# A change to a kernel

A Trainium2 kernel in Tile for eight cores. Each change is traced through the code before it is run; then its result is given, and at the end why.

## The inputs

From the reference program:

~~~python
D_MODEL = 2048
BATCH = 1
SEQ = 512
DEPTH = 1
N_MIXERS = 3
EPS = 1e-6
GLA_HEADS = 4
GLA_DK = D_MODEL // 2
GLA_DV = D_MODEL
GLA_HK = GLA_DK // GLA_HEADS
GLA_HV = GLA_DV // GLA_HEADS
GLA_RANK = 16
GLA_TAU = 16.0
GLA_CHUNK = 64
GLA_IN = 2 * GLA_DK + 2 * GLA_DV + GLA_RANK
POOL_WINDOWS = (2, 4, 8, 16)
POOL_GROUPS = 4
POOL_GW = D_MODEL // POOL_GROUPS
DIFF_HEADS = 8
DIFF_HD = D_MODEL // DIFF_HEADS // 2
DIFF_VD = 2 * DIFF_HD
Q_BLOCK = 128
REL_BUCKETS = 32
REL_MAX_DIST = 128
FFN_HIDDEN = ((8 * D_MODEL + 3 * 256 - 1) // (3 * 256)) * 256
N_GLA = (DEPTH + 2) // N_MIXERS
N_POOL = (DEPTH + 1) // N_MIXERS
N_DIFF = DEPTH // N_MIXERS
kernel_name = "hybrid_gla_pool_diffattn_trunk"
_drawn_inputs = setup_float32
def setup_float32(seed: int = 0) -> dict:
    key = jax.random.key(0)
    ks = jax.random.split(key, 20)
    D = D_MODEL
    nrm = jax.random.normal
    out_scale = (2 * DEPTH) ** -0.5
    return {
        "x": nrm(ks[0], (BATCH, SEQ, D), jnp.float32),
        "norm_g": 1.0 + 0.02 * nrm(ks[1], (DEPTH, 2, D), jnp.float32),
        "gla_w_in": nrm(ks[2], (N_GLA, D, GLA_IN), jnp.float32) * D ** -0.5,
        "gla_w_a2": nrm(ks[3], (N_GLA, GLA_RANK, GLA_DK), jnp.float32) * GLA_RANK ** -0.5,
        "gla_b_a": 0.1 * nrm(ks[4], (N_GLA, GLA_DK), jnp.float32),
        "gla_g_norm": 1.0 + 0.02 * nrm(ks[5], (N_GLA, GLA_HV), jnp.float32),
        "gla_w_out": nrm(ks[6], (N_GLA, GLA_DV, D), jnp.float32) * GLA_DV ** -0.5 * out_scale,
        "pool_w": nrm(ks[7], (N_POOL, POOL_GROUPS, POOL_GW, POOL_GW), jnp.float32) * POOL_GW ** -0.5,
        "pool_scale": 1.0 + 0.1 * nrm(ks[8], (N_POOL, D), jnp.float32),
        "diff_w_in": nrm(ks[9], (N_DIFF, D, 3 * D), jnp.float32) * D ** -0.5,
        "diff_q_gain": 1.0 + 0.02 * nrm(ks[10], (N_DIFF, DIFF_HD), jnp.float32),
        "diff_k_gain": 1.0 + 0.02 * nrm(ks[11], (N_DIFF, DIFF_HD), jnp.float32),
        "diff_lambda": 0.1 * nrm(ks[12], (N_DIFF, 4, DIFF_HD), jnp.float32),
        "diff_sub_gain": 1.0 + 0.02 * nrm(ks[13], (N_DIFF, DIFF_VD), jnp.float32),
        "diff_w_out": nrm(ks[14], (N_DIFF, D, D), jnp.float32) * D ** -0.5 * out_scale,
        "rel_bias": 0.5 * nrm(ks[15], (REL_BUCKETS, 2 * DIFF_HEADS), jnp.float32),
        "ffn_w_gu": nrm(ks[16], (DEPTH, D, 2 * FFN_HIDDEN), jnp.float32) * D ** -0.5,
        "ffn_w_down": nrm(ks[17], (DEPTH, FFN_HIDDEN, D), jnp.float32) * FFN_HIDDEN ** -0.5 * out_scale,
    }
def setup_float32(seed=0):
    import zlib
    import numpy as np
    out = dict(_drawn_inputs(seed))
    spreads = {}
    factors = {'norm_g': 2.774, 'gla_b_a': 3.188, 'gla_g_norm': 6.643}
    for name, (base, spread) in spreads.items():
        noise = np.random.default_rng([zlib.crc32(name.encode()), seed]).standard_normal(out[name].shape)
        drawn = base * np.exp(spread * noise) if base else spread * noise
        out[name] = __import__('jax').numpy.asarray(drawn.astype(out[name].dtype))
    for name, factor in factors.items():
        out[name] = (out[name] * factor).astype(out[name].dtype)
    return out
def setup_inputs():
    return {k: jnp.asarray(v).astype(jnp.bfloat16) for k, v in setup_float32(0).items()}
~~~

## The kernel

This version passes the check below.

~~~python
import numpy as np
import concourse.bass as bass
from concourse import mybir
from concourse.replica_groups import get_hbm_peer
BF = mybir.dt.bfloat16
F32 = mybir.dt.float32
U8 = mybir.dt.uint8
ACT = mybir.ActivationFunctionType
ALU = mybir.AluOpType
ENG = mybir.EngineType
GROUPS = [list(range(8))]
EPS = 1e-6
D = 2048
KT = 16
FH = 5632
LEVELS = (128, 64, 32, 16)
REP = "R p f -> S p R f"
def input_shard_spec():
    return {
        "x": (None, "hbm", None),
    }
def _masks():
    s = np.arange(128)[:, None]
    t = np.arange(128)[None, :]
    m = np.zeros((128, 4, 128), np.uint8)
    for i, c in enumerate((64, 32, 16)):
        m[:, i, :] = (s // (2 * c) == t // (2 * c)) & (s % (2 * c) < c) & (t % (2 * c) >= c)
    m[:, 3, :] = (s // 16 == t // 16) & (s <= t)
    return m
def kernel(tc, ins, outs):
    nc = tc.nc
    x = ins["x"][0]
    w_in = ins["gla_w_in"][0]
    out = outs[0][0]
    perm = tc.sbuf_pool(name="perm", bufs=1)
    psum = tc.psum_pool(name="psum", bufs=1)
    order = tc.manual_schedule()
    with perm as pp, psum as ps, order:
        def mm(shape=(128, 512), dt=F32, name="mm"):
            return ps.tile(list(shape), dt, name=name, tag="mm", bufs=6)
        def sm(shape, dt, name):
            return ps.tile(shape, dt, name=name, tag="sm", bufs=2)
        recent = []
        def load(out_, in_, depth=None):
            d = nc.sync.dma_start(out=out_, in_=in_)
            if depth is not None and len(recent) >= depth:
                after(d, recent[-depth])
            recent.append(d)
            return d
        def after(a, b):
            tc.add_manual_dep(a.ins, b.ins.name,
                              mybir.DependencyInfo(mybir.DependencyClass.Sync, mybir.DependencyReason.DATA),
                              reason="dma order")
        with tc.sbuf_pool(name="ph1", bufs=1) as p1:
            xn = [p1.tile([128, 1024], BF, name=f"xn{j}", tag="kb2", bufs=4) for j in range(4)]
            rows = p1.tile([16, 128], BF, name="rows")
            def xload(j):
                c, i = divmod(j, 2)
                eng = nc.scalar if j == 2 else nc.sync
                eng.dma_start(out=xn[j][:], in_=x[i * 128:(i + 1) * 128, c * 1024:(c + 1) * 1024])
            xload(0)
            xload(1)
            identf = pp.tile([128, 128], F32, name="identf")
            identb = pp.tile([128, 128], BF, name="identb")
            onesf = pp.tile([128, 256], F32, name="onesf")
            nc.scalar.dma_start(out=rows[0:16, :], in_=ins["norm_g"][0, 0, :].rearrange("(k p) -> k p", p=128))
            nc.gpsimd.memset(onesf[:, 0:128], 1.0)
            nc.gpsimd.affine_select(out=identf[:], in_=onesf[:, 0:128], pattern=[[-1, 128]], compare_op=ALU.is_equal,
                                    fill=0.0, base=0, channel_multiplier=1)
            xload(2)
            warm = pp.tile([128, 512], BF, name="warm")
            nc.vector.memset(warm[:], 0.0)
            nc.vector.tensor_copy(identb[:], identf[:])
            pid = nc.sync.partition_id()
            h = nc.sync.snap(pid // 2)
            pidg = nc.gpsimd.partition_id()
            half = nc.gpsimd.snap(pidg % 2)
            peer = nc.gpsimd.snap((pidg + 1) % 2 + (pidg // 2) * 2)
            onesb = pp.tile([128, 128], BF, name="onesb")
            mhalf = pp.tile([128, 2], F32, name="mhalf")
            masks = pp.tile([128, 4, 128], U8, name="masks")
            cols = pp.tile([128, 16], F32, name="cols")
            colp = pp.tile([128, 8], F32, name="colp")
            wo = pp.tile([128, KT, 256], BF, name="wo")
            gub0 = pp.tile([128, KT, 448], BF, name="gub0")
            gua = pp.tile([128, KT, 2, 256], BF, name="gua")
            xr = pp.tile([128, 2, 2, 256], BF, name="xr")
            x1h = pp.tile([128, 2, 2, 256], BF, name="x1h")
            oT = [[pp.tile([128, 8, 256], BF, name=f"oT{i}{c}") for c in range(2)] for i in range(2)]
            h2 = [[pp.tile([128, 8, 256], BF, name=f"h2_{i}{b}") for b in range(2)] for i in range(2)]
            sg = [pp.tile([128, 8, 2], F32, name=f"sg{i}") for i in range(2)]
            xT = p1.tile([128, KT, 256], BF, name="xT")
            wk = p1.tile([128, KT, 256], BF, name="wk")
            wq = p1.tile([128, KT, 256], BF, name="wq")
            wv = p1.tile([128, KT, 512], BF, name="wv")
            wr = p1.tile([128, KT, 512], BF, name="wr")
            wa = p1.tile([128, KT, 16], BF, name="wa")
            wa2 = p1.tile([16, 256], BF, name="wa2")
            rowp = p1.tile([8, 128], BF, name="rowp")
            xs = p1.tile([128, 512], BF, name="xs")
            S_rx = p1.tile([128, 1024], BF, name="S_rx")
            shared = [S_rx[:], xr[:]] + [t[:] for g in oT for t in g] + [t[:] for g in h2 for t in g] + [t[:] for t in sg]
            entry = tc.collective(replica_groups=GROUPS, shared_outs=shared, sems=10)
            cc = entry.__enter__()
            mkt = nc.inline_tensor(_masks(), name="c_masks")
            wiv = w_in.rearrange("(k p) c -> p k c", p=128)
            def wload(dst, base, n, parts):
                s = KT // parts
                for j in range(parts):
                    load(dst[:, j * s:(j + 1) * s, :], wiv[:, j * s:(j + 1) * s, bass.ds(base, n)])
            for q in range(4):
                load(wk[:, 4 * q:4 * q + 4, :], wiv[:, 4 * q:4 * q + 4, bass.ds(h * 256 + 1024, 256)])
                if q == 0:
                    xload(3)
            load(wa[:], wiv[:, :, 6144:6160])
            for b in range(2):
                nc.sync.dma_start(out=rowp[b:b + 1, :], in_=ins["norm_g"][0, 1:2, bass.ds(b * 1024 + pid * 128, 128)])
            nc.sync.dma_start(out=rowp[2:4, :], in_=ins["gla_b_a"][0, bass.ds(h * 256, 256)].rearrange("(k p) -> k p", p=128))
            nc.sync.dma_start(out=rowp[4:8, :], in_=ins["gla_g_norm"][0, :].rearrange("(k p) -> k p", p=128))
            nc.sync.dma_start(out=wa2[:], in_=ins["gla_w_a2"][0, :, bass.ds(h * 256, 256)])
            wload(wv, h * 512 + 2048, 512, 8)
            wload(wq, h * 256, 256, 2)
            for c in range(2):
                for j in range(2):
                    load(wr[:, 8 * j:8 * j + 8, c * 256:(c + 1) * 256],
                         wiv[:, 8 * j:8 * j + 8, bass.ds(h * 512 + 4096 + c * 256, 256)])
                if c == 0:
                    nc.sync.dma_start(out=masks[:], in_=mkt[:, :, :])
            wov = ins["gla_w_out"][0].rearrange("(k p) c -> p k c", p=128)
            guv = ins["ffn_w_gu"][0].rearrange("(k p) c -> p k c", p=128)
            def guload(js, first=None):
                for j in js:
                    for g in range(2):
                        ks = slice(4 * j, 4 * j + 4)
                        d = load(gua[:, ks, g, :], guv[:, ks, bass.ds(pid * 704 + g * FH, 256)], 4)
                        if first is not None:
                            after(d, first)
                            first = None
            def gbload(dst, g, js, first=None):
                for j in js:
                    ks = slice(4 * j, 4 * j + 4)
                    d = load(dst[:, ks, :], guv[:, ks, bass.ds(pid * 704 + g * FH + 256, 448)], 3)
                    if first is not None:
                        after(d, first)
                        first = None
            def load_rest(first):
                for j in range(2):
                    for b in range(2):
                        d = load(wo[:, 8 * j:8 * j + 8, b * 128:(b + 1) * 128],
                             wov[:, 8 * j:8 * j + 8, bass.ds(b * 1024 + pid * 128, 128)], 3)
                        if j == 0 and b == 1:
                            after(d, first)
                guload(range(2))
            nc.vector.memset(onesb[:], 1.0)
            nc.gpsimd.memset(onesf[:, 128:256], 1.0)
            nc.gpsimd.memset(mhalf[:], -0.5)
            scT = [p1.tile([128, 128], BF, name=f"scT{i}") for i in range(2)]
            for i in range(2):
                nc.gpsimd.memset(scT[i][:], 0.0)
            pw = mm(name="pw")
            for _ in range(5):
                nc.tensor.matmul(pw[:], warm[:, 0:128], warm[:], start=True, stop=True)
            E = p1.tile([128, 8, 512], BF, name="E")
            ssq = p1.tile([128, 4], F32, name="ssq")
            rstd = p1.tile([128, 2], F32, name="rstd")
            def square(j):
                nc.scalar.activation(E[:, 2 * j:2 * j + 2, :].rearrange("p a b -> p (a b)"), xn[j][:], ACT.Square,
                                     scale=D ** -0.5, accum_out=ssq[:, j:j + 1])
            def flip(j):
                c, i = divmod(j, 2)
                pt = [mm((128, n, 128), BF, "pt") for n in (5, 3)]
                for k in range(8):
                    nc.tensor.transpose(pt[k // 5][:, k % 5, :], xn[j][:, k * 128:(k + 1) * 128], identb[:])
                nc.vector.tensor_tensor(xT[:, 8 * c:8 * c + 5, i * 128:(i + 1) * 128], pt[0][:],
                                        cols[:, 8 * c:8 * c + 5].unsqueeze(2).to_broadcast([128, 5, 128]), ALU.mult)
                for k in range(5, 8):
                    nc.scalar.activation(xT[:, 8 * c + k, i * 128:(i + 1) * 128], pt[1][:, k - 5, :], ACT.Copy,
                                         scale=cols[:, 8 * c + k:8 * c + k + 1])
            def key(j, k0):
                for k in range(k0, k0 + 4):
                    nc.tensor.matmul(pk[j][:], wk[:, k, j * 128:(j + 1) * 128], xT[:, k, :],
                                     start=(k == 0), stop=(k == KT - 1))
            pc = sm([128, 16], BF, "pc")
            nc.tensor.transpose(pc[:], rows[:], identb[0:16, 0:16])
            nc.vector.tensor_copy(cols[:, 0:16], pc[:])
            square(0)
            flip(0)
            flip(1)
            flip(2)
            pk = [mm((128, 256), F32, "pk") for _ in range(2)]
            key(0, 0)
            key(1, 0)
            flip(3)
            square(1)
            square(2)
            nc.vector.scalar_tensor_tensor(E[:, 6:8, :].rearrange("p a b -> p (a b)"), xn[3][:], 1.0 / D, xn[3][:],
                                           ALU.mult, ALU.mult, accum_out=ssq[:, 3:4])
            for q in range(1, 4):
                for j in range(2):
                    key(j, 4 * q)
            nc.vector.tensor_tensor(rstd[:], ssq[:, 0:2], ssq[:, 2:4], ALU.add)
            nc.vector.tensor_scalar(rstd[:], rstd[:], EPS, None, ALU.add)
            nc.gpsimd.tensor_tensor(rstd[:], rstd[:], mhalf[:, 0:2], ALU.pow)
            for b in range(2):
                for i in range(2):
                    at = i * 256 + b * 128
                    nc.gpsimd.tensor_copy(xs[:, at:at + 128], xn[2 * b + i][:, bass.ds(peer * 128, 128)])
                    nc.gpsimd.tensor_copy(xr[:, i, bass.ds(half, 1), b * 128:b * 128 + 128].rearrange("p o c -> p (o c)"),
                                          xn[2 * b + i][:, bass.ds(pidg * 128, 128)])
            for arm in tc.SwitchCoreId([ENG.Pool], n=128):
                nbr = get_hbm_peer(arm.pa)
                for i in range(2):
                    cc.remote_dma(xr[:, i, arm.logical % 2, :], xs[:, i * 256:(i + 1) * 256], remote_sem=cc.sems[8],
                                  pid=nbr.peer_pid, routing_id=nbr.peer_routing_id, dma_engine_mask=nbr.peer_dma_mask)
            cc.wait_inc(cc.sems[8], 32, acquire=[xr[:]])
            xf = p1.tile([128, 2, 2, 2, 128], BF, name="xf")
            quads = [[(t, c) for t in range(4) for c in range(4)] for _ in range(2)]
            def flip_x(i, n):
                xv = xr[:].rearrange("p i u (b q c) -> p i (u b) q c", b=2, c=32)
                xo = xf[:].rearrange("p i u b (q t) -> p i (u b) q t", t=32)
                for _ in range(min(n, len(quads[i]))):
                    t, c = quads[i].pop(0)
                    nc.vector.transpose(out=xo[32 * c:32 * c + 32, i, :, t, :], in_=xv[32 * t:32 * t + 32, i, :, c, :])
            S_own = p1.tile([128, 1024], BF, name="S_own", tag="kb2", bufs=4)
            nc.gpsimd.memset(S_own[:], 0.0)
            dg = p1.tile([128, 2, 2, 128], BF, name="dg")
            rbc = p1.tile([128, 256], F32, name="rbc")
            pa = sm([128, 2, 16], F32, "pa")
            for i in range(2):
                for k in range(KT):
                    nc.tensor.matmul(pa[:, i, :], xT[:, k, i * 128:(i + 1) * 128], wa[:, k, :],
                                     start=(k == 0), stop=(k == KT - 1))
            alt = p1.tile([128, 2, 16], BF, name="alt")
            for i in range(2):
                nc.vector.tensor_scalar(alt[:, i, :], pa[:, i, :], rstd[:, i:i + 1], None, ALU.mult)
            def jit(t):
                return t.rearrange("p (i j t) -> p j i t", i=2, j=2)
            def role(t, c, u):
                return t.rearrange("p (J u c) -> p J u c", u=2, c=c)[:, :, u, :]
            kb = p1.tile([128, 512], BF, name="kb")
            qb = p1.tile([128, 512], BF, name="qb")
            vb = p1.tile([128, 2, 512], BF, name="vb", tag="kb2", bufs=4)
            QK = [p1.tile([128, 512], BF, name=f"QK{li}") for li in range(4)]
            Qd = p1.tile([128, 512], BF, name="Qd")
            Kd = p1.tile([128, 512], BF, name="Kd")
            qin = p1.tile([128, 512], BF, name="qin")
            kdec = p1.tile([128, 512], BF, name="kdec")
            pz = [sm([128, 256], F32, "pz") for _ in range(2)]
            za = p1.tile([128, 2, 256], F32, name="za")
            t1 = p1.tile([128, 2, 256], F32, name="t1")
            bS = p1.tile([128, 2, 256], F32, name="bS")
            blast = p1.tile([128, 2], F32, name="blast")
            bflat = bS[:].rearrange("p j t -> p (j t)")
            def value(i, k0, k1):
                for k in range(k0, k1):
                    nc.tensor.matmul(pv[i][:], xT[:, k, i * 128:(i + 1) * 128], wv[:, k, :],
                                     start=(k == 0), stop=(k == KT - 1))
            def value_out(i):
                nc.scalar.activation(vb[:, i, :], pv[i][:], ACT.Copy, scale=rstd[:, i:i + 1])
            pv = [mm(name="pv") for _ in range(2)]
            value(0, 0, 2)
            value(1, 0, 2)
            pal = sm([16, 256], BF, "pal")
            for i in range(2):
                nc.tensor.transpose(pal[:, i * 128:(i + 1) * 128], alt[:, i, :], identb[:])
            alr = p1.tile([16, 256], BF, name="alr")
            nc.vector.tensor_copy(alr[:], pal[:])
            pc2 = sm([128, 8], BF, "pc2")
            nc.tensor.transpose(pc2[:], rowp[:], identb[0:8, 0:8])
            nc.vector.tensor_copy(colp[:], pc2[:])
            value(0, 2, 4)
            for j in range(2):
                nc.tensor.matmul(pz[j][:], wa2[:, j * 128:(j + 1) * 128], alr[:], start=True, stop=True)
            for j in range(2):
                nc.vector.tensor_scalar(t1[:, 1 - j, :], pz[1 - j][:], colp[:, 3 - j:4 - j], 0.0, ALU.add, ALU.min)
                nc.scalar.activation(za[:, j, :], pz[j][:], ACT.Abs, bias=colp[:, 2 + j:3 + j])
            nc.scalar.activation(za[:], za[:], ACT.Exp, scale=-1.0)
            nc.scalar.activation(za[:], za[:], ACT.Ln, bias=1.0)
            dum = p1.tile([128, 1], F32, name="dum")
            nc.scalar.activation(dum[:], onesf[:, 0:1], ACT.Exp)
            for i in range(2):
                nc.vector.tensor_scalar(dg[:, 0, i, :], identf[:], rstd[:, i:i + 1], None, ALU.mult)
                nc.vector.scalar_tensor_tensor(dg[:, 1, i, :], identf[:], rstd[:, i:i + 1], dg[:, 0, i, :],
                                               ALU.mult, ALU.subtract)
            value(1, 2, 4)
            for k in (4, 6):
                value(0, k, k + 2)
                value(1, k, k + 2)
            prb = mm((128, 256), F32, "prb")
            for e in range(2):
                nc.tensor.matmul(prb[:], onesb[:], dg[:, e, :, :], start=(e == 0), stop=(e == 1))
            nc.vector.tensor_copy(rbc[:], prb[:])
            nc.vector.scalar_tensor_tensor(t1[:], t1[:], -160.0, za[:], ALU.max, ALU.subtract)
            for j in range(2):
                nc.vector.tensor_tensor_scan(bS[:, j, :], onesf[:], t1[:, j, :], 0.0, ALU.mult, ALU.add)
            nc.vector.tensor_scalar(blast[:], bS[:, :, 255], 1.0 / 16, None, ALU.mult)
            for j in range(2):
                nc.vector.tensor_tensor(jit(kb[:])[:, j, :, :], pk[j][:].rearrange("p (i t) -> p i t", i=2),
                                        rbc[:].rearrange("p (i t) -> p i t", i=2), ALU.mult)
            for k in range(8, KT, 2):
                value(0, k, k + 2)
                value(1, k, k + 2)
            def fac(n, src, scale):
                nc.scalar.activation(jit(E[:, n, :]), src.rearrange("p (j i t) -> p j i t", j=2, i=2), ACT.Exp, scale=scale)
            for j in range(2):
                nc.scalar.activation(jit(E[:, 7, :])[:, j, :, :], bS[:, j, :].rearrange("p (i t) -> p i t", i=2), ACT.Exp,
                                     scale=-1.0 / 16, bias=blast[:, j:j + 1])
            nc.vector.tensor_tensor(kdec[:], kb[:], E[:, 7, :], ALU.mult)
            dl = p1.tile([128, 512], F32, name="dl", tag="dl", bufs=3)
            bv = bflat.rearrange("p (J c) -> p J c", c=16)
            nc.vector.tensor_tensor(dl[:].rearrange("p (J c) -> p J c", c=16), bv,
                                    bv[:, :, 7:8].to_broadcast([128, 32, 16]), ALU.subtract)
            value_out(0)
            value_out(1)
            fac(4, dl[:], 1.0 / 16)
            fac(5, dl[:], -1.0 / 16)
            def level(li, pool=True):
                c = LEVELS[li]
                dl = p1.tile([128, 512], F32, name="dl", tag="dl", bufs=3)
                bv = bflat.rearrange("p (J u c) -> p J u c", u=2, c=c)
                dv = dl[:].rearrange("p (J u c) -> p J u c", u=2, c=c)
                nJ = 256 // c
                ref = bv[:, :, 0, c - 1:c].to_broadcast([128, nJ, c])
                nc.vector.tensor_tensor(dv[:, :, 0, :], ref, bv[:, :, 0, :], ALU.subtract)
                d = nc.vector.tensor_tensor(dv[:, :, 1, :], bv[:, :, 1, :], ref, ALU.subtract)
                fac(li, dl[:], 1.0 / 16)
                if pool:
                    key_role(li)
                return d
            def key_role(li):
                c = LEVELS[li]
                if li:
                    nc.gpsimd.tensor_tensor(role(QK[li][:], c, 0), role(kb[:], c, 0), role(E[:, li, :], c, 0), ALU.mult)
                else:
                    nc.gpsimd.tensor_tensor(QK[0][:, 0:256], kb[:, 0:256], E[:, 0, 0:256], ALU.mult)
            def query(pq, i, j, k0=0, k1=KT):
                for k in range(k0, k1):
                    nc.tensor.matmul(pq[:, j, :], wq[:, k, j * 128:(j + 1) * 128], xT[:, k, i * 128:(i + 1) * 128],
                                     start=(k == 0), stop=(k == KT - 1))
            def query_ev(i, pq):
                sl = slice(i * 256, (i + 1) * 256)
                d = nc.vector.scalar_tensor_tensor(
                    qb[:, sl].rearrange("p (j t) -> p j t", j=2), pq[:], 1.0 / 16,
                    rbc[:, i * 128:(i + 1) * 128].unsqueeze(1).to_broadcast([128, 2, 128]), ALU.mult, ALU.mult)
                nc.vector.tensor_tensor(Qd[:, sl], qb[:, sl], E[:, 4, sl], ALU.mult)
                for li in (3, 2, 1):
                    c = LEVELS[li]
                    nc.vector.tensor_tensor(role(QK[li][:, sl], c, 1), role(qb[:, sl], c, 1),
                                            role(E[:, li, sl], c, 1), ALU.mult)
                return d
            def query_in(i):
                sl = slice(i * 256, (i + 1) * 256)
                if i == 1:
                    nc.vector.tensor_tensor(QK[0][:, sl], qb[:, sl], E[:, 0, sl], ALU.mult)
                nc.vector.tensor_tensor(qin[:, sl], qb[:, sl], E[:, 6, sl], ALU.mult)
            rg = [p1.tile([128, 512], BF, name=f"rg{i}") for i in range(2)]
            def gate(i, v0, v1, hooks=()):
                n = v1 - v0
                pr = mm((128, n, 128), F32, "pr")
                for v in range(v0, v1):
                    for k in range(KT):
                        nc.tensor.matmul(pr[:, v - v0, :], wr[:, k, v * 128:(v + 1) * 128], xT[:, k, i * 128:(i + 1) * 128],
                                         start=(k == 0), stop=(k == KT - 1))
                        for hv, hk, fn in hooks:
                            if (hv, hk) == (v, k):
                                fn()
                rt = p1.tile([128, 512], F32, name="rt", tag="rt", bufs=2)
                nc.vector.tensor_tensor(rt[:, 0:n * 128].rearrange("p (v t) -> p v t", v=n), pr[:],
                                        rbc[:, i * 128:(i + 1) * 128].unsqueeze(1).to_broadcast([128, n, 128]), ALU.mult)
                nc.scalar.activation(rg[i][:, v0 * 128:v1 * 128], rt[:, 0:n * 128], ACT.Silu)
            psc = [None, None]
            def scores(i, hook=None):
                pS = psc[i] = sm([128, 4, 128], F32, "psc")
                for li in range(4):
                    for j in range(2):
                        sl = slice(i * 256 + j * 128, i * 256 + (j + 1) * 128)
                        L, R = (QK[li + 1], QK[li + 1]) if li < 3 else (Kd, Qd)
                        nc.tensor.matmul(pS[:, li, :], L[:, sl], R[:, sl], start=(j == 0), stop=(j == 1))
                if hook:
                    hook()
            def scores_ev(i):
                pS = psc[i]
                nc.vector.tensor_copy(scT[i][0:64, 64:128], pS[0:64, 0, 64:128])
                for li in range(1, 4):
                    nc.vector.copy_predicated(scT[i][:], masks[:, li, :], pS[:, li, :])
            scX = p1.tile([128, 128], BF, name="scX")
            def cross_mm():
                pX = mm((128, 128), F32, "pX")
                for j in range(2):
                    nc.tensor.matmul(pX[:], QK[0][:, j * 128:(j + 1) * 128], QK[0][:, 256 + j * 128:256 + (j + 1) * 128],
                                     start=(j == 0), stop=(j == 1))
                return pX
            def cross_ev(pX):
                nc.scalar.copy(scX[:], pX[:])
            def mix(i):
                po = mm((128, 4, 128), F32, "po")
                for arm in tc.SwitchCoreId([ENG.PE], n=128):
                    carry = arm.logical % 2 == 1
                    for v in range(4):
                        vs = slice(v * 128, (v + 1) * 128)
                        nc.tensor.matmul(po[:, v, :], vb[:, i, vs], scT[i][:], start=True, stop=(i == 0 and not carry))
                        if i == 1:
                            nc.tensor.matmul(po[:, v, :], vb[:, 0, vs], scX[:], start=False, stop=not carry)
                        for j in range(2 if carry else 0):
                            nc.tensor.matmul(po[:, v, :], S_rx[:, j * 512 + v * 128:j * 512 + (v + 1) * 128],
                                             qin[:, i * 256 + j * 128:i * 256 + (j + 1) * 128], start=False, stop=(j == 1))
                sq = p1.tile([128, 512], BF, name="sq", tag="sq", bufs=2)
                nc.scalar.activation(sq[:], po[:].rearrange("p v t -> p (v t)"), ACT.Square, scale=512 ** -0.5)
                return po, sq
            rso = p1.tile([128, 2], F32, name="rso")
            pbc = [None, None]
            def norm(i, sq):
                pn = sm([128, 1], F32, "pn")
                for v in range(4):
                    nc.tensor.matmul(pn[:], sq[:, v * 128:(v + 1) * 128], onesb[:, 0:1], start=(v == 0), stop=(v == 3))
                nc.vector.tensor_scalar(rso[:, i:i + 1], pn[:], EPS, None, ALU.add)
                nc.gpsimd.tensor_tensor(rso[:, i:i + 1], rso[:, i:i + 1], mhalf[:, 0:1], ALU.pow)
            def spread(i):
                dg3 = p1.tile([128, 2, 128], BF, name="dg3", tag="dg3", bufs=2)
                nc.vector.tensor_scalar(dg3[:, 0, :], identf[:], rso[:, i:i + 1], None, ALU.mult)
                nc.vector.scalar_tensor_tensor(dg3[:, 1, :], identf[:], rso[:, i:i + 1], dg3[:, 0, :], ALU.mult, ALU.subtract)
                return dg3
            def spread_mm(i, dg3):
                pbc[i] = sm([128, 128], F32, "pbc")
                for e in range(2):
                    nc.tensor.matmul(pbc[i][:], onesb[:], dg3[:, e, :], start=(e == 0), stop=(e == 1))
            pay1 = p1.tile([128, 1024], BF, name="pay1", tag="kb2", bufs=4)
            payA, payB = pay1[:, 0:512], pay1[:, 512:1024]
            kdT = p1.tile([128, 2, 2, 128], BF, name="kdT")
            pSs = []
            def flip_keys():
                pkt = sm([128, 2, 2, 128], BF, "pkt")
                for i in range(2):
                    for j in range(2):
                        nc.tensor.transpose(pkt[:, i, j, :], kdec[:, i * 256 + j * 128:i * 256 + (j + 1) * 128], identb[:])
                nc.vector.tensor_copy(kdT[:], pkt[:])
            def own_state(then):
                pSs.extend(mm(name="pS") for _ in range(2))
                for arm in tc.SwitchCoreId([ENG.PE], n=128):
                    if arm.logical % 2 == 0:
                        for j in range(2):
                            for i in range(2):
                                nc.tensor.matmul(pSs[j][:], kdT[:, i, j, :], vb[:, i, :], start=(i == 0), stop=(i == 1))
                    then()
            pq0 = mm((128, 2, 128), F32, "pq")
            query(pq0, 0, 0, 0, 4)
            flip_keys()
            query(pq0, 0, 0, 4)
            query(pq0, 0, 1, 0, 4)
            own_state(lambda: query(pq0, 0, 1, 4))
            level(3)
            level(2)
            nc.vector.tensor_tensor(Kd[:], kb[:], E[:, 5, :], ALU.mult)
            level(1, False)
            for arm in tc.SwitchCoreId([ENG.Activation, ENG.DVE], n=128):
                if arm.logical % 2 == 0:
                    nc.scalar.copy(S_own[:, 0:512], pSs[0][:])
                    nc.vector.tensor_copy(S_own[:, 512:1024], pSs[1][:])
            for arm in tc.SwitchCoreId([ENG.Pool], n=128):
                nbr = get_hbm_peer(arm.pa)
                to = dict(pid=nbr.peer_pid, routing_id=nbr.peer_routing_id, dma_engine_mask=nbr.peer_dma_mask)
                cc.remote_dma(S_rx[:], S_own[:], remote_sem=cc.sems[0], **to)
            cc.wait_inc(cc.sems[0], 16, acquire=[S_rx[:]])
            key_role(1)
            fac(6, bflat, 1.0 / 16)
            load_rest(query_ev(0, pq0))
            level(0)
            query_in(0)
            if True:
                pend = {}
                def send(dst, src, sem, done=True):
                    n = cc.remote_dma_broadcast_einops(dst, src, remote_sem=cc.sems[sem], repeat=REP)
                    tot, outs_ = pend.get(sem, (0, []))
                    pend[sem] = (tot + n, outs_ + [dst])
                    if done:
                        cc.wait_inc(cc.sems[sem], pend[sem][0], acquire=pend[sem][1])
                gate(0, 0, 2)
                pq1 = mm((128, 2, 128), F32, "pq")
                query(pq1, 1, 0)
                scores(0)
                scores_ev(0)
                query(pq1, 1, 1)
                tt = [p1.tile([128, 512], BF, name=f"tt{i}") for i in range(2)]
                pay = (payA, payB)
                po, sq = [None, None], [None, None]
                def domix(i):
                    po[i], sq[i] = mix(i)
                query_ev(1, pq1)
                query_in(1)
                def part(i, c):
                    for v in (2 * c, 2 * c + 1):
                        vs = slice(v * 128, (v + 1) * 128)
                        nc.vector.scalar_tensor_tensor(tt[i][:, vs], po[i][:, v, :], colp[:, 4 + v:5 + v], rg[i][:, vs],
                                                       ALU.mult, ALU.mult)
                def sendo(i, c):
                    cs = slice(c * 256, (c + 1) * 256)
                    d = nc.vector.tensor_tensor(pay[i][:, cs].rearrange("p (v t) -> p v t", v=2),
                                            tt[i][:, cs].rearrange("p (v t) -> p v t", v=2),
                                            pbc[i][:].unsqueeze(1).to_broadcast([128, 2, 128]), ALU.mult)
                    send(oT[i][c][:], pay[i][:, cs], 7 if (i, c) == (0, 1) else 1 + i + c)
                    return d
                def donorm(i, sq):
                    norm(i, sq)
                    part(i, 0)
                    flip_x(0, 2)
                dgA, dgB = [], []
                gate(0, 2, 4, [(2, 5, lambda: domix(0)), (3, 2, lambda: donorm(0, sq[0])), (3, 15, lambda: dgA.append(spread(0)))])
                pX = cross_mm()
                cross_ev(pX)
                scores(1)
                def send0():
                    spread_mm(0, dgA[0])
                    sendo(0, 0)
                    scores_ev(1)
                    part(0, 1)
                    guload((2,), sendo(0, 1))
                gate(1, 0, 2, [(0, 4, send0)])
                pyA, pyB = ([mm((128, 256), F32, "py") for _ in range(2)] for _ in range(2))
                flip_x(0, 8)
                gate(1, 2, 4, [(2, 11, lambda: domix(1)), (3, 9, lambda: donorm(1, sq[1])), (3, 15, lambda: dgB.append(spread(1)))])
                def outk(py, i, ks, blk, last):
                    for n, k in enumerate(ks):
                        hh, v = divmod(k, 4)
                        rhs = oT[i][v // 2][:, 2 * hh:2 * hh + 2, (v % 2) * 128:(v % 2 + 1) * 128]
                        nc.tensor.matmul(py[blk][:], wo[:, k, blk * 128:(blk + 1) * 128], rhs,
                                         start=(k == 0), stop=(last and n == len(ks) - 1))
                pay2 = [pp.tile([128, 2, 256], BF, name=f"pay2_{i}") for i in range(2)]
                spay = [pp.tile([128, 2], F32, name=f"spay{i}") for i in range(2)]
                sq2 = [pp.tile([128, 2, 256], BF, name=f"sq2_{i}") for i in range(2)]
                def finish_blk(py, i, b):
                    nc.vector.tensor_tensor(x1h[:, b, i, :].rearrange("p (u t) -> p u t", u=2),
                                            py[b][:].rearrange("p (u t) -> p u t", u=2), xf[:, i, :, b, :], ALU.add)
                    d = nc.scalar.activation(pay2[i][:, b, :], x1h[:, b, i, :], ACT.Copy, scale=colp[:, b:b + 1])
                    send(h2[i][b][:], pay2[i][:, b, :], 6 if i else 4 + b, done=(b == i))
                    nc.scalar.activation(sq2[i][:, b, :], x1h[:, b, i, :], ACT.Square, scale=D ** -0.5)
                    return d
                def ssq2(i):
                    pq2 = sm([128, 2], F32, "pq2")
                    for u in range(2):
                        for b in range(2):
                            nc.tensor.matmul(pq2[:, u:u + 1], sq2[i][:, b, u * 128:(u + 1) * 128], onesb[:, 0:1],
                                             start=(b == 0), stop=(b == 1))
                    nc.vector.tensor_copy(spay[i][:], pq2[:])
                    send(sg[i][:], spay[i][:], 5 + 4 * i)
                allk = list(range(KT))
                k1 = [k for k in allk if k % 4 < 2]
                k2 = [k for k in allk if k % 4 >= 2]
                outk(pyA, 0, k1, 0, False)
                outk(pyA, 0, k1[:4], 1, False)
                spread_mm(1, dgB[0])
                sendo(1, 0)
                part(1, 1)
                sendo(1, 1)
                flip_x(0, 16)
                outk(pyA, 0, k1[4:], 1, False)
                outk(pyA, 0, k2, 0, True)
                guload((3,), finish_blk(pyA, 0, 0))
                flip_x(1, 8)
                outk(pyA, 0, k2, 1, True)
                finish_blk(pyA, 0, 1)
                flip_x(1, 16)
                outk(pyB, 1, k1, 0, False)
                outk(pyB, 1, k1, 1, False)
                outk(pyB, 1, k2, 0, True)
                ssq2(0)
                finish_blk(pyB, 1, 0)
                outk(pyB, 1, k2, 1, True)
                gbload(gub0, 0, range(4), finish_blk(pyB, 1, 1))
                rb = []
                dg2 = [pp.tile([128, 2, 2, 128], BF, name=f"dg2_{i}") for i in range(2)]
                def stat2(i):
                    st = pp.tile([128, 2], F32, name=f"st{i}")
                    nc.vector.tensor_reduce(st[:], sg[i][:].rearrange("p r u -> p u r"), axis=mybir.AxisListType.X, op=ALU.add)
                    nc.vector.tensor_scalar(st[:], st[:], EPS, None, ALU.add)
                    nc.gpsimd.tensor_tensor(st[:], st[:], mhalf[:, 0:2], ALU.pow)
                    for u in range(2):
                        nc.vector.tensor_scalar(dg2[i][:, 0, u, :], identf[:], st[:, u:u + 1], None, ALU.mult)
                        nc.vector.scalar_tensor_tensor(dg2[i][:, 1, u, :], identf[:], st[:, u:u + 1], dg2[i][:, 0, u, :],
                                                       ALU.mult, ALU.subtract)
                def rms2(i):
                    prb = sm([128, 256], F32, "prb2")
                    for e in range(2):
                        nc.tensor.matmul(prb[:], onesb[:], dg2[i][:, e, :, :], start=(e == 0), stop=(e == 1))
                    r2 = pp.tile([128, 256], F32, name=f"r2_{i}")
                    nc.scalar.copy(r2[:], prb[:])
                    rb.append(r2)
                def proj2(i, ws, hook=None):
                    pg = [mm(name="pg") for _ in ws]
                    for rs in (range(8), range(8, 12), range(12, 16)) if hook else (range(8), range(8, 16)):
                        for n, w in enumerate(ws):
                            for k in rs:
                                par, r = divmod(k, 8)
                                nc.tensor.matmul(pg[n][:, 0:256], w(k), h2[i][par][:, r, :],
                                                 start=(k == 0), stop=(k == KT - 1))
                            if hook and rs.start == 0 and n == len(ws) - 1:
                                hook()
                    return pg
                def wsel(m, g):
                    if m < 2:
                        return lambda k: gua[:, k, g, m * 128:(m + 1) * 128]
                    if m < 5:
                        return lambda k: (gub0, gub1)[g][:, k, (m - 2) * 128:(m - 1) * 128]
                    return lambda k: gut[:, k, :]
                first = proj2(0, [wsel(0, 0), wsel(0, 1), wsel(1, 0), wsel(1, 1)], lambda: ssq2(1))
                stat2(0)
                rms2(0)
            entry.__exit__(None, None, None)
        with tc.sbuf_pool(name="ph2", bufs=1, reuse_waits="tile") as p2:
            gub1 = p2.tile([128, KT, 448], BF, name="gub1")
            wd = p2.tile([128, 44, 256], BF, name="wd")
            gut = p2.tile([128, KT, 128], BF, name="gut")
            x1t = p2.tile([128, 2, 2, 2, 128], BF, name="x1t")
            GRP = ((0, 1), (2, 3), (4,))
            actg = [[p2.tile([128, 8, 256 * len(g)], BF, name=f"ag{i}_{gi}") for gi, g in enumerate(GRP)] for i in range(2)]
            tailg = [p2.tile([128, 8, 256], BF, name=f"tg{i}") for i in range(2)]
            ogat = [p2.tile([128, 2, 8, 128], BF, name=f"og{T}") for T in range(4)]
            wdv = ins["ffn_w_down"][0]
            gbload(gub1, 1, range(4))
            tr = wdv.rearrange("(r q) c -> q r c", r=8)
            for b in range(2):
                cb = slice(b * 128, (b + 1) * 128)
                wb = bass.ds(b * 1024 + pid * 128, 128)
                for r in range(8):
                    load(wd[:, r * 5:(r + 1) * 5, cb], wdv[r * 704:r * 704 + 640, wb].rearrange("(k p) c -> p k c", p=128), 4)
                for g in range(2):
                    load(wd[64 * g:64 * g + 64, 40:44, cb], tr[640:704, 4 * g:4 * g + 4, wb], 4)
            shared = [t[:] for g in actg for t in g] + [t[0:64, :, :] for t in tailg] + [t[:] for t in ogat]
            with tc.collective(replica_groups=GROUPS, shared_outs=shared, sems=10) as cc:
                pend.clear()
                def glu(i, dst, g, u, n):
                    g1 = p2.tile([128, 256], F32, name="g1", tag="g1", bufs=2)
                    s1 = p2.tile([128, 256], F32, name="s1", tag="s1", bufs=2)
                    s2 = p2.tile([128, 256], F32, name="s2", tag="s2", bufs=2)
                    nc.vector.tensor_tensor(g1[0:n, :], g, rb[i][0:n, :], ALU.mult)
                    nc.scalar.activation(s1[0:n, :], g1[0:n, :], ACT.Silu)
                    nc.vector.tensor_tensor(s2[0:n, :], s1[0:n, :], rb[i][0:n, :], ALU.mult)
                    nc.vector.tensor_tensor(dst, u, s2[0:n, :], ALU.mult)
                def group(i, gi):
                    g = GRP[gi]
                    ap = p2.tile([128, 512], BF, name="ap", tag="ap", bufs=2)
                    ahead = first if (i, gi) == (0, 0) else []
                    if (i, gi) == (1, 0):
                        for m in g:
                            ahead += proj2(i, [wsel(m, 0), wsel(m, 1)])
                        rms2(1)
                    for q, m in enumerate(g):
                        pg, pu = ahead[2 * q:2 * q + 2] or proj2(i, [wsel(m, 0), wsel(m, 1)])
                        if (i, m) == (0, 1):
                            stat2(1)
                        glu(i, ap[:, q * 256:(q + 1) * 256], pg[:, 0:256], pu[:, 0:256], 128)
                    send(actg[i][gi][:], ap[:, 0:256 * len(g)], i, done=False)
                def remainder(i):
                    (pm,) = proj2(i, [wsel(5, 0)])
                    ut = p2.tile([64, 256], F32, name="ut", tag="ut", bufs=2)
                    nc.scalar.copy(ut[:], pm[64:128, 0:256])
                    tl = p2.tile([64, 256], BF, name="tl", tag="tl", bufs=2)
                    glu(i, tl[:], pm[0:64, 0:256], ut[:], 64)
                    send(tailg[i][0:64, :, :], tl[:], i)
                    nc.sync.dma_start(out=tailg[i][64:128, 0:4, :], in_=tailg[i][0:64, 4:8, :])
                group(0, 0)
                group(1, 0)
                group(0, 1)
                for gg in range(2):
                    nc.vector.tensor_copy(gut[:, :, gg * 64:(gg + 1) * 64], (gub0, gub1)[gg][:, :, 384:448])
                x1v = x1h[:].rearrange("p b i (h q t) -> p (b i h) q t", h=2, t=32)
                x1tv = x1t[:].rearrange("p b i h (f c) -> p (b i h) f c", c=32)
                for fq in range(4):
                    for tq in range(4):
                        nc.vector.transpose(out=x1tv[32 * tq:32 * tq + 32, :, fq, :], in_=x1v[32 * fq:32 * fq + 32, :, tq, :])
                group(0, 2)
                remainder(0)
                group(1, 1)
                group(1, 2)
                remainder(1)
                def store(T, b):
                    nc.sync.dma_start(out=out[T * 128:T * 128 + 128, b * 1024:(b + 1) * 1024],
                                      in_=ogat[T][:, b, :, :].rearrange("p r c -> p (r c)"))
                for T, b in ((0, 0), (0, 1), (2, 0), (2, 1), (1, 0), (1, 1), (3, 0), (3, 1)):
                        hf, i = divmod(T, 2)
                        c0 = b * 128
                        py = mm((128, 128), F32, "pd")
                        for gi, g in enumerate(GRP):
                            for qq, m in enumerate(g):
                                for r in range(8):
                                    nc.tensor.matmul(py[:], actg[i][gi][:, r, qq * 256 + hf * 128:qq * 256 + (hf + 1) * 128],
                                                     wd[:, r * 5 + m, c0:c0 + 128], start=(gi == 0 and qq == 0 and r == 0), stop=False)
                        for c in range(4):
                            nc.tensor.matmul(py[:], tailg[i][:, c, hf * 128:(hf + 1) * 128], wd[:, 40 + c, c0:c0 + 128],
                                             start=False, stop=(c == 3))
                        ob = p2.tile([128, 128], BF, name="ob", tag="ob", bufs=4)
                        nc.vector.tensor_tensor(ob[:], py[:], x1t[:, b, i, hf, :], ALU.add)
                        send(ogat[T][:, b, :, :], ob[:], 2 + 2 * T + b)
                        store(T, b)
~~~

## The check

Each version is built for the chip and then run in the instruction-level simulator with its race detector on. The run must end, and the outputs must be finite and agree with the reference within bounds. A version can fail by a data race, a semaphore race, a deadlock, NaN or inf, wrong values, a read of memory that it has not written, or a refusal by the build. The simulator fills memory that was never written with NaN and refuses most reads of bytes that still belong to an earlier tile. Tile gives a tile its slot at its first write; tiles of one tag take their slots in the order in which the code first writes them, while other ready work may be reordered; a deadlock over slots is found when the kernel is built. The race detector takes semaphore waits and drains, with what follows from them, as order. Queue order serves between TensorE's matmuls and transposes, except in the row-tile case below; on another engine it does not order a compute instruction's write after an earlier compute instruction's read, whatever the distance. It also counts as data races, when nothing orders them, two engines on one PSUM bank and 32-partition quadrant, reads included; two matmuls from different row tiles of one tiling mode into one bank and quadrant; and two Pool instructions in which different Q7 cores both read or both write the same 16 partitions, the cores being counted from each operand's start partition. A wait on an engine's compute instruction covers its earlier compute instructions. Most reads of SBUF or PSUM bytes last written under another tensor's name are refused, padding included.

## Change 1, to the kernel above

~~~diff
--- before.py
+++ after.py
@@ -95,7 +95,7 @@
             wv = p1.tile([128, KT, 512], BF, name="wv")
             wr = p1.tile([128, KT, 512], BF, name="wr")
             wa = p1.tile([128, KT, 16], BF, name="wa")
-            wa2 = p1.tile([16, 256], BF, name="wa2")
+            wa2 = p1.tile([48, 256], BF, name="wa2")
             rowp = p1.tile([8, 128], BF, name="rowp")
             xs = p1.tile([128, 512], BF, name="xs")
             S_rx = p1.tile([128, 1024], BF, name="S_rx")
@@ -113,11 +113,12 @@
                 if q == 0:
                     xload(3)
             load(wa[:], wiv[:, :, 6144:6160])
-            for b in range(2):
-                nc.sync.dma_start(out=rowp[b:b + 1, :], in_=ins["norm_g"][0, 1:2, bass.ds(b * 1024 + pid * 128, 128)])
+            nc.sync.dma_start(out=rowp[0:2, :],
+                              in_=ins["norm_g"][0, 1, :].rearrange("(b c) -> b c", b=2)[:, bass.ds(pid * 128, 128)])
             nc.sync.dma_start(out=rowp[2:4, :], in_=ins["gla_b_a"][0, bass.ds(h * 256, 256)].rearrange("(k p) -> k p", p=128))
             nc.sync.dma_start(out=rowp[4:8, :], in_=ins["gla_g_norm"][0, :].rearrange("(k p) -> k p", p=128))
-            nc.sync.dma_start(out=wa2[:], in_=ins["gla_w_a2"][0, :, bass.ds(h * 256, 256)])
+            for i in range(2):
+                nc.sync.dma_start(out=wa2[32 * i:32 * i + 16, :], in_=ins["gla_w_a2"][0, :, bass.ds(h * 256, 256)])
             wload(wv, h * 512 + 2048, 512, 8)
             wload(wq, h * 256, 256, 2)
             for c in range(2):
@@ -230,9 +231,10 @@
                 for k in range(KT):
                     nc.tensor.matmul(pa[:, i, :], xT[:, k, i * 128:(i + 1) * 128], wa[:, k, :],
                                      start=(k == 0), stop=(k == KT - 1))
-            alt = p1.tile([128, 2, 16], BF, name="alt")
+            alt = p1.tile([128, 2, 32], BF, name="alt")
+            nc.gpsimd.memset(alt[:], 0.0)
             for i in range(2):
-                nc.vector.tensor_scalar(alt[:, i, :], pa[:, i, :], rstd[:, i:i + 1], None, ALU.mult)
+                nc.vector.tensor_scalar(alt[:, i, 0:16], pa[:, i, :], rstd[:, i:i + 1], None, ALU.mult)
             def jit(t):
                 return t.rearrange("p (i j t) -> p j i t", i=2, j=2)
             def role(t, c, u):
@@ -260,17 +262,18 @@
             pv = [mm(name="pv") for _ in range(2)]
             value(0, 0, 2)
             value(1, 0, 2)
-            pal = sm([16, 256], BF, "pal")
-            for i in range(2):
-                nc.tensor.transpose(pal[:, i * 128:(i + 1) * 128], alt[:, i, :], identb[:])
-            alr = p1.tile([16, 256], BF, name="alr")
+            pal = sm([64, 128], BF, "pal")
+            nc.tensor.transpose(pal[:], alt[:].rearrange("p i r -> p (i r)"), identb[:])
+            alr = p1.tile([64, 128], BF, name="alr")
             nc.vector.tensor_copy(alr[:], pal[:])
             pc2 = sm([128, 8], BF, "pc2")
             nc.tensor.transpose(pc2[:], rowp[:], identb[0:8, 0:8])
             nc.vector.tensor_copy(colp[:], pc2[:])
             value(0, 2, 4)
             for j in range(2):
-                nc.tensor.matmul(pz[j][:], wa2[:, j * 128:(j + 1) * 128], alr[:], start=True, stop=True)
+                for i in range(2):
+                    nc.tensor.matmul(pz[j][:, i * 128:(i + 1) * 128], wa2[32 * i:32 * i + 16, j * 128:(j + 1) * 128],
+                                     alr[32 * i:32 * i + 16, :], start=True, stop=True)
             for j in range(2):
                 nc.vector.tensor_scalar(t1[:, 1 - j, :], pz[1 - j][:], colp[:, 3 - j:4 - j], 0.0, ALU.add, ALU.min)
                 nc.scalar.activation(za[:, j, :], pz[j][:], ACT.Abs, bias=colp[:, 2 + j:3 + j])
~~~

### Trace

**Step 1. Hunks.**
- Hunk 1: `wa2` grows from 16 to 48 partitions, still 256 bf16 (512 bytes) per partition, in `p1`.
- Hunk 2: two one-row loads of `rowp[b:b + 1, :]` become one two-row load. `wa2` is loaded twice, at partitions 0-15 and 32-47.
- Hunk 3: `alt` becomes `[128, 2, 32]`, zeroed by a Pool memset. VectorE writes columns 0:16 of each half.
- Hunk 4: `pal` (tag `sm`) becomes `[64, 128]`, written by one transpose. `alr` becomes `[64, 128]`. Each `pz[j]` (tag `sm`, one bank) is written by two matmuls: `i=0` from partitions 0-15 into columns 0:128, `i=1` from partitions 32-47 into columns 128:256.

**Step 2. The `rowp` load.** Is the source the same data? `ins["norm_g"][0, 1, :]` has 2048 elements, and `"(b c) -> b c"` with b=2 gives `[2, 1024]`. The slice `bass.ds(pid * 128, 128)` takes columns pid*128 to pid*128+127; the last start is 7*128 = 896, ending at 1024. Row b starts at element b*1024 + pid*128, as before. The destination is two partitions of 128 elements. Partitions 2-3 and 4-7 keep their own loads, so all 8 rows that the `pc2` transpose reads are written.

**Step 3. The `wa2` loads.** For `i=0` the destination is `wa2[0:16, :]`, for `i=1` it is `wa2[32:48, :]`, each from the same 16x256 block at column h*256. Partitions 16-31 are never written. Does anything read them? The only reader is `wa2[32 * i:32 * i + 16, j * 128:(j + 1) * 128]`, that is 0:16 and 32:48. The unwritten rows lie outside both reads.

**Step 4. `alt`.** `nc.gpsimd.memset(alt[:], 0.0)` covers 64 bf16 per partition. VectorE then writes `alt[:, 0, 0:16]` (flat 0-15) and `alt[:, 1, 0:16]` (flat 32-47). Flat 16-31 and 48-63 keep zero. The overlap of Pool write and VectorE write is a dependency inside one tile, which Tile guards with a semaphore. Pool may write SBUF.

Could the memset's place in the Pool queue close a cycle? It follows `cc.wait_inc(cc.sems[8], 32, ...)` and the `S_own` memset. The peer's send that meets that wait is issued before the peer's own wait and depends on `xs` and `xn`, not on `alt`. `S_own` takes the slot of `xn0`, whose readers (`square`, `flip`, the Pool copies) all come earlier. No cycle appears; the memset is merely late.

**Step 5. The transpose.** `alt[:].rearrange("p i r -> p (i r)")` is `[128, 64]`. Its transpose is `[64, 128]`, matching `pal`. Row 32*i + r of `pal` is `alt[:, i, r]`, so i=0 sits at partitions 0-15 and i=1 at 32-47. The output is bf16 with unit step and 128 elements per partition, an even run on an aligned start, so every pair fills one word. The copy to `alr` covers all 64 partitions, all written.

Slots of `sm` in order of first write: `pa`, `pal`, `pc2`, `pz[0]`, `pz[1]`. With two slots, `pal` uses the second, `pc2` reuses that of `pa` after the two `tensor_scalar` reads, `pz[0]` that of `pal` after the `alr` copy, and `pz[1]` that of `pc2` after the `colp` copy. None of these releases depends on a later tile.

**Step 6. The `pz` matmuls, operands.** Trip j=0, i=0: stationary `wa2[0:16, 0:128]`, moving `alr[0:16, :]`, output `pz[0][:, 0:128]`. Trip j=0, i=1: stationary `wa2[32:48, 0:128]`, moving `alr[32:48, :]`, output `pz[0][:, 128:256]`. Trip j=1, i=1 is the same into `pz[1]`. Stationary and moving share a start partition each time, 0 or 32, which are legal row tile starts. Values: `pz[j][:, i*128 + t]` gets the sum over 16 ranks for token block i, the earlier meaning.

Does the second `start=True` damage the first half? It clears the `has_written` bits over the bank in the written quadrants, but not the data, and no later matmul accumulates into `pz[j]`. The columns are disjoint, so the stored numbers survive that flag.

**Step 7. The `pz` matmuls, order.** With K=16, each matmul occupies one 32-row strip of the array. The first is on row tile 0, the second on row tile 32, both over 128 columns, so the tiling mode is the same. Each output spans partitions 0-127, hence all four quadrants. `pz[j]` is `[128, 256]` F32, 1024 bytes per partition, inside one 2 KiB bank. So i=0 and i=1 write the same bank in the same four quadrants from different row tiles.

What orders them? The two are adjacent on the TensorE queue, with no wait or other engine's instruction between them, and they touch disjoint columns. Queue order would serve between TensorE instructions of one row tile, but not across row tiles of one tiling mode that write one bank and quadrant. The Trainium skill's PSUM page says that different row tiles cannot access one bank at the same time, that software must synchronise them, and that disjoint columns still collide.

Does Tile add a semaphore? Its bank tracking gives two TensorE instructions queue order only, which is not enough in the row-tile case; giving each row tile its own PSUM tile is one cure. Here both write the one tile `pz[j]`. Nothing in the loop supplies an order, and the pattern occurs for j=0 and again for j=1.

**Step 8. Nearby pairs.** j=0,i=1 (row 32) is followed by j=1,i=0 (row 0), but `pz[0]` and `pz[1]` occupy different banks, so that pair does not conflict. The `value` matmuls around them use K=128 and other banks (`mm`). The readers of `pz` (VectorE `tensor_scalar`, ScalarE `Abs`) touch different `pz` tiles in crossed order before swapping, and these lines are unchanged.

**Step 9. Space.** `alt` grows 64 bytes per partition, `alr` shrinks 256, and `wa2` is unchanged per partition. The pool does not grow in raw bytes.

**Step 10. Weighing.** Shapes, values, initialisation and slots all hold. The fault is Step 7: two matmuls on row tiles 0 and 32 write one bank and the same quadrants with only queue order between them. It is present on every schedule, and the race detector counts it. The forecast is that the run is stopped by a PSUM data race at the `pz[0]` pair.

Verdict before the run: it fails with a data race (chance of passing: 4 in 100).

### Result

The version failed with a data race.

~~~text
concourse.bass_interp.WorkerRaceCondition: Worker process crashed during simulation: 3 (exit code 1), 4 (exit code 1), 5 (exit code 1), 6 (exit code 1), 8 (exit code 1)
Worker 3 raised bass_rust.PsumBankConflict: PSUM bank conflict (core 2): PE WRITE(pz_620) and the earlier PE WRITE(pz_620) both use PSUM bank 6, partitions 0-31, and nothing orders them: the earlier instruction is PE instruction #222 and engine PE is only synchronized with PE instructions through #214. PSUM collision: two Tensor Engine matmuls from different row tiles (stationary operands at SBUF partitions 0 and 32, tiling mode 32x128) write the same PSUM bank quadrant (partitions 0-127 and 0-127) without ordering. The PE array runs different row tiles of one tiling mode concurrently; on trn2 [cut]
Prior Instruction I-641 :  PE Matmult wait:S[DVE_88]>=14 out=[dt.float32@pz_620_set:[[256, 128], [1, 128]]] in=[dt.bfloat16@alr_634_set:[[128, 16], [1, 128]], dt.bfloat16@wa2_152_set:[[256, 16], [1, 128]]] start_tensor_calc=True stop_tensor_calc=True tile_size=(32, 128) tile_position=(0, 0) ldweights=False  layer=timed_kernel
Current Instruction I-642 :  PE Matmult out=[dt.float32@pz_620_set+128:[[256, 128], [1, 128]]] in=[dt.bfloat16@alr_634_set+4096:[[128, 16], [1, 128]], dt.bfloat16@wa2_152_set+8192:[[256, 16], [1, 128]]] start_tensor_calc=True stop_tensor_calc=True tile_size=(32, 128) tile_position=(32, 0) ldweights=False  update:S[PE_88]+=4 layer=timed_kernel
Prior Instruction Traceback:
File "kernel.py", line 275, in kernel
nc.tensor.matmul(pz[j][:, i * 128:(i + 1) * 128], wa2[32 * i:32 * i + 16, j * 128:(j + 1) * 128],
Current Instruction Traceback:
File "kernel.py", line 275, i
~~~

## Trying a fix

Step 7 found it: I-641 and I-642, row tiles 0 and 32, both write `pz_620` in bank 6, partitions 0-127, with PE synchronized only through #214. The message is cut afterwards. Giving each row tile its own `pz` tile keeps the single transpose; both evacuation lines must follow.

~~~diff
--- before.py
+++ after.py
@@ -271,11 +271,15 @@
             nc.vector.tensor_copy(colp[:], pc2[:])
             value(0, 2, 4)
-            for j in range(2):
-                for i in range(2):
-                    nc.tensor.matmul(pz[j][:, i * 128:(i + 1) * 128], wa2[32 * i:32 * i + 16, j * 128:(j + 1) * 128],
+            for i in range(2):
+                for j in range(2):
+                    nc.tensor.matmul(pz[i][:, j * 128:(j + 1) * 128], wa2[32 * i:32 * i + 16, j * 128:(j + 1) * 128],
                                      alr[32 * i:32 * i + 16, :], start=True, stop=True)
-            for j in range(2):
-                nc.vector.tensor_scalar(t1[:, 1 - j, :], pz[1 - j][:], colp[:, 3 - j:4 - j], 0.0, ALU.add, ALU.min)
-                nc.scalar.activation(za[:, j, :], pz[j][:], ACT.Abs, bias=colp[:, 2 + j:3 + j])
+            for i in range(2):
+                for j in range(2):
+                    js = slice(j * 128, (j + 1) * 128)
+                    nc.vector.tensor_scalar(t1[:, j, (1 - i) * 128:(2 - i) * 128], pz[1 - i][:, js],
+                                            colp[:, 2 + j:3 + j], 0.0, ALU.add, ALU.min)
+                    nc.scalar.activation(za[:, j, i * 128:(i + 1) * 128], pz[i][:, js], ACT.Abs,
+                                         bias=colp[:, 2 + j:3 + j])
             nc.scalar.activation(za[:], za[:], ACT.Exp, scale=-1.0)
             nc.scalar.activation(za[:], za[:], ACT.Ln, bias=1.0)
~~~

Row tile 0 writes only `pz[0]` and row tile 32 only `pz[1]`; two live tiles never share a bank, and two writes from one row tile need only queue order. `pz[1]` likely reuses the bank of `pc2`, ordered through the `colp` copy. The risk is the eight evacuations, two engines reading each bank, which Tile orders within a tile, and a swapped index. Space is unchanged, so a pass is the likelier result. Chance of passing: 90 in 100.

The patched version passed the check.

The pass confirms that one `pz` tile per row tile removes the race in the simulator; the patched version was not run on a chip. The patch cures the fault, since no bank is written from both row tiles unordered, and gives up no part of the change. Its price is eight evacuations of 128 columns in place of four of 256. No other printed place needs mending. No run tested the `rowp` or `alt` hunks alone.

## Why change 1 failed

The rule is that queue order does not serve two TensorE writes from different row tiles of one tiling mode into one PSUM bank and quadrant. It stands in the check's text and on the Trainium skill's PSUM page, and Tile leaves such a pair to queue order. Before the change, one 16-row matmul from partition 0 wrote each `pz[j]`, so there was no such pair.

A chip would be harmed too: the PSUM page measured error 1004 for such writes at 4 or more fp32 columns. This kernel on a chip: not run.

The trace in hindsight. Step 7 decided it, with the right pair, bank sharing and missing order.

Step 5 is false in "Slots of `sm` in order of first write: `pa`, `pal`, `pc2`": `pc` is written first, by the transpose of `rows`. So `pa` takes the second slot and `pal` the one `pc` leaves; the later reuses it lists still hold.

Step 4 is false in treating `cc.wait_inc(cc.sems[8], 32, ...)` as a Pool wait that the `alt` memset queues behind: that call executes nothing and does not hold Pool, so no cycle could start there.

The failing run settles step 7's question whether Tile adds a semaphore: it adds none between the pair. The patched version keeps the `wa2`, `alt`, `alr` and `rowp` edits and passed with them together; the pass does not bear out step 5's slot order or step 4's wait.

To carry over. When a matmul is split into pieces whose operands start at different 32-partition rows, check whether the pieces write one PSUM bank and quadrant with no wait between them; disjoint columns and TensorE queue order do not protect different row tiles of one tiling mode.
